# A change to a kernel

A Trainium2 kernel in raw Bass. Each change is traced through the code before it is run; then its result is given, and at the end why.

## The inputs

From the reference program:

~~~python
D_MODEL = 1024
BATCH = 1
SEQ = 1024
DEPTH = 2
DEC_BATCH = 1
DEC_SEQ = 32
PAST_LEN = 512
CHUNK = 64
QBLOCK = 128
HEAD_DIM = 64
ROPE_THETA = 10000.0
EPS = 1e-6
NEG = -1e30
A_HEADS = 4
A_KV_HEADS = 2
A_GROUP = A_HEADS // A_KV_HEADS
WINDOW = 128
B_HEADS = 4
B_SUB = HEAD_DIM // 2
C_HEADS = 4
C_NOPE = 64
C_ROPE = 32
C_QK = C_NOPE + C_ROPE
C_V = 64
C_Q_RANK = 256
C_KV_RANK = 128
M_HEADS = 4
N_MEM = 256
D_FF = 2816
CONV_W = 3
MIX_WIDTH = A_HEADS * HEAD_DIM + B_HEADS * HEAD_DIM + C_HEADS * C_V + M_HEADS * HEAD_DIM
IN_SIZES = (A_HEADS * HEAD_DIM, A_KV_HEADS * HEAD_DIM, A_KV_HEADS * HEAD_DIM,
            2 * B_HEADS * B_SUB, 2 * B_HEADS * B_SUB, B_HEADS * HEAD_DIM,
            C_Q_RANK, C_KV_RANK, C_ROPE, M_HEADS * HEAD_DIM)
IN_COLS = sum(IN_SIZES)
kernel_name = "hybrid_stream_encoder_step"
~~~

The reference program's inputs, by name, type and shape:

~~~text
x_prompt: float32 [1, 1024, 1024]
x_sample: float32 [1, 32, 1024]
cache_a_k: float32 [2, 1, 128, 2, 64]
cache_a_v: float32 [2, 1, 128, 2, 64]
cache_b_k: float32 [2, 1, 512, 8, 32]
cache_b_v: float32 [2, 1, 512, 4, 64]
cache_c_kv: float32 [2, 1, 512, 128]
cache_c_pe: float32 [2, 1, 512, 32]
cache_mem_k: float32 [2, 1, 256, 4, 64]
cache_mem_v: float32 [2, 1, 256, 4, 64]
state_conv: float32 [2, 1, 2, 5632]
mem_prompt: float32 [1, 256, 1024]
norm1_g: float32 [2, 1024]
w_in: float32 [2, 1024, 1952]
a_qn_g: float32 [2, 64]
a_kn_g: float32 [2, 64]
a_sinks: float32 [2, 4]
b_qn_g: float32 [2, 32]
b_kn_g: float32 [2, 32]
b_lambda: float32 [2, 4, 32]
b_subln_g: float32 [2, 64]
c_cq_g: float32 [2, 256]
c_ckv_g: float32 [2, 128]
c_wuq: float32 [2, 256, 384]
c_wukv: float32 [2, 128, 512]
c_qn_g: float32 [2, 96]
c_kn_g: float32 [2, 96]
m_norm_g: float32 [2, 1024]
m_wkv: float32 [2, 1024, 512]
m_qn_g: float32 [2, 64]
m_kn_g: float32 [2, 64]
w_o: float32 [2, 1024, 1024]
norm2_g: float32 [2, 1024]
f_win: float32 [2, 1024, 5632]
f_conv_w: float32 [2, 3, 5632]
f_conv_b: float32 [2, 5632]
f_wout: float32 [2, 2816, 1024]
~~~

## The kernel

This version passes the check below. Parts that the changes do not touch are left out, as marked.

~~~python
import concourse.bass as bass
from concourse import mybir
F32 = mybir.dt.float32
F32R = mybir.dt.float32r
ALU = mybir.AluOpType
ACT = mybir.ActivationFunctionType
AX = mybir.AxisListType
P = 128
DEPTH, D, SEQ, DEC, PAST = 2, 1024, 1024, 32, 512
KC = D // P
T = SEQ + DEC
PT_TILES = SEQ // P
TILES = PT_TILES + 1
BANDS, BAND = 3, T // 3
DFF = 2816
FC = DFF // P
# ... lines 17 to 19 left out
HD = 64
NMEM = 256
# ... lines 22 to 24 left out
def build_program(nc, I, O, consts):
# ... lines 26 to 29 left out
    R_X = R_H + 2 * KC * T * 4
    R_Q = R_X + KC * T * 4
    R_V = R_Q + KC * T * 4
    R_W = R_V + 13 * 256 * 4
    R_END = 229344
# ... lines 35 to 38 left out
        def take(self, name, shape, dtype=F32):
            n = 4
            for s in shape[1:]:
                n *= s
            names[0] += 1
            t = nc_alloc(f"{name}_{names[0]}", list(shape), dtype, offset=self.at)
            self.at += (n + 31) // 32 * 32
            assert self.at <= self.end, (name, self.at - self.end)
            return t
    rc = Region(R_C, R_H)
    ident = rc.take("ident", [P, P])
    mean_w = rc.take("mean_w", [P, P])
    head_mean_w = rc.take("head_mean_w", [P, P])
    rope = rc.take("rope", [P, TILES, ROPE_COLS])
    cols = rc.take("cols", [P, 3, P])
    eps_c = rc.take("eps_c", [P, 1])
    lam_c = rc.take("lam_c", [P, 2])
    neglam = rc.take("neglam", [P, 1])
    subln_c = rc.take("subln_c", [P, 1])
# ... lines 58 to 62 left out
    h_hi = rh.take("h_hi", [P, KC, T], F32R)
    h_lo = rh.take("h_lo", [P, KC, T], F32R)
# ... lines 65 to 74 left out
    v_big = Region(R_V, R_W).take("v_big", [P, 13, 256])
    sumsq = Region(R_V, R_W).take("sumsq", [P, T])
    v_am = Region(R_W, R_END).take("v_am", [P, 10 * 128])
    v_a = v_am[:, :].rearrange("p (t c) -> p t c", c=128)
    v_m = v_am[:, 0:1024].rearrange("p (t c) -> p t c", c=256)
    ckv_t = Region(R_W, R_END).take("ckv_t", [P, T])
    R_W2 = R_W + 5120
# ... lines 82 to 87 stand in the diff
        return all_sems[-1]
    class S:
# ... lines 90 to 93 left out
        small_loaded = sem("small_loaded")
        data_loaded0 = sem("data_loaded0")
        data_loaded1 = sem("data_loaded1")
        out0 = sem("out0")
        out1 = sem("out1")
        out2 = sem("out2")
        out3 = sem("out3")
        hi_done = sem("hi_done")
        lo_done = sem("lo_done")
        z_done = sem("z_done")
        z_copied = sem("z_copied")
        sq_done = sem("sq_done")
        ss_done = sem("ss_done")
        rt_done = sem("rt_done")
        dve_step = sem("dve_step")
        fin_done = sem("fin_done")
        tr_low = sem("tr_low")
# ... lines 111 to 113 left out
        tr_done = sem("tr_done")
        tr_copied = sem("tr_copied")
        v_out = sem("v_out")
        pool_step = sem("pool_step")
        s_done = sem("s_done")
# ... lines 119 to 126 stand in the diff
        norm_root = sem("norm_root")
        norm_inv = sem("norm_inv")
# ... lines 129 to 148 left out
        pv_done = sem("pv_done")
        o_copied = sem("o_copied")
# ... lines 151 to 163 left out
        h_ready = sem("h_ready")
# ... lines 165 to 168 left out
    def chain(eng, sem):
        count = [0]
        def link(ins):
            count[0] += 1
            ins.then_inc(sem, 1)
            eng.wait_ge(sem, count[0])
        return link
    def tile_rows(t):
        return P if t < PT_TILES else DEC
    def setup():
# ... lines 179 to 182 left out
        with nc.Block() as block:
            @block.gpsimd
            def _(pool):
                pool.memset(ident[:, :], 0.0).then_inc(S.pool_step, 1)
                pool.wait_ge(S.pool_step, 1)
                pool.affine_select(out=ident[:, :], in_=ident[:, :], compare_op=ALU.not_equal, fill=1.0, base=0,
                                   pattern=[[-1, P]], channel_multiplier=1).then_inc(S.pool_step, 1)
            @block.sync
            def _(sp):
                sp.dma_start(x_in[:, 0:PT_TILES, :], I["x_prompt"][0].rearrange("(t p) d -> p t d", p=P)).then_inc(S.data_loaded0, 16)
                sp.dma_start(x_in[0:DEC, PT_TILES, :], I["x_sample"][0]).then_inc(S.data_loaded1, 16)
                sp.dma_start(rope[:, 0:PT_TILES, :], consts["rope"].rearrange("(t p) c -> p t c", p=P)).then_inc(S.small_loaded, 16)
                sp.dma_start(rope[0:DEC, PT_TILES, :], consts["rope"][PAST:PAST + DEC, :]).then_inc(S.small_loaded, 16)
                sp.wait_ge(S.small_loaded, 32)
# ... lines 197 to 210 left out
            def _(act):
                for n, (k, g) in enumerate(groups):
                    act.wait_ge(S.tr_done, n + 1)
                    c = 512 if g < 2 else DEC
                    act.copy(x_t[:, k, 512 * g:512 * g + c], ps[:, n % 4, 0:c]).then_inc(S.tr_copied, 1)
                    if g == 2:
                        act.wait_ge(S.tr_copied, n + 1)
                        if k >= 2:
                            act.wait_ge(S.x_sq, k - 1)
                        act.activation(sq[:, k % 2, :], x_t[:, k, :], ACT.Square).then_inc(S.sq_done, 1)
            @block.vector
            def _(dve):
                dve.memset(mean_w[:, :], 1.0 / D)
                dve.memset(eps_c[:, :], EPS)
                dve.memset(head_mean_w[:, :], 0.0).then_inc(S.dve_step, 1)
                dve.wait_ge(S.dve_step, 1)
                dve.memset(head_mean_w[0:64, 0:64], 1.0 / HD)
                dve.memset(head_mean_w[64:128, 64:128], 1.0 / HD)
                add_squares(dve, sq)
# ... lines 230 to 249 left out
        def roots(self, act):
            for b in range(BANDS):
                act.wait_ge(S.norm_mean, b + 1)
                act.activation(self.root[:, b * BAND:(b + 1) * BAND], ps[:, self.banks[b], 0:BAND], ACT.Sqrt,
                               bias=eps_c[:, 0:1]).then_inc(S.norm_root, 1)
# ... lines 255 to 259 left out
        def high(self, act, k):
            act.wait_ge(S.norm_h, k + 1)
            act.copy(h_hi[:, k, :], self.h[:, k % 2, :]).then_inc(S.norm_hi, 1)
        def low(self, eng, k, sem):
            eng.wait_ge(S.norm_hi, k + 1)
            eng.wait_ge(S.norm_h, k + 1)
            eng.tensor_tensor(h_lo[:, k, :], self.h[:, k % 2, :], h_hi[:, k, :].bitcast(F32), ALU.subtract).then_inc(sem, 1)
# ... lines 267 to 423 left out
    def pieces_block(layer, pieces, start, loads=(), late_loads=(), norm=None, order=None, over_results=None, results_size=0):
# ... lines 425 to 524 left out
        with nc.Block() as block:
# ... lines 526 to 723 left out
                def high(g):
                    p, s = G[g]
                    if not p.splits:
                        return
                    if p.cached is None:
                        act.wait_ge(S.res_done, n_i[g] + 1)
                    elif s == 0 and late_loads:
                        act.wait_ge(S.data_loaded0, 16 * len(late_loads))
                    src, hi, lo = split_views(g)
                    act.copy(hi, src).then_inc(S.act_hi, 1)
# ... lines 734 to 750 left out
            def _(dve):
# ... lines 752 to 803 left out
                def results(g):
# ... lines 805 to 837 left out
                    ins.then_inc(S.res_done, 1)
                def low(g):
                    p, s = G[g]
                    if not p.splits:
                        return
                    dve.wait_ge(S.act_hi, f_i[g] + 1)
                    if p.normed:
                        dve.wait_ge(S.res_done, n_i[g] + 1)
                    elif s == 0 and late_loads:
                        dve.wait_ge(S.data_loaded0, 16 * len(late_loads))
                    src, hi, lo = split_views(g)
                    dve.tensor_tensor(lo, src, hi.bitcast(F32), ALU.subtract).then_inc(S.fin_done, 1)
                def low_turned(g):
                    if not G[g][0].after:
                        return
                    dve.wait_ge(S.tr_copied, tr_n[g] + 1)
                    src, hi, lo = after_views(g)
                    dve.tensor_tensor(lo, src, hi.bitcast(F32), ALU.subtract).then_inc(S.tr_low, 1)
# ... lines 856 to 865 left out
            def _(pool):
# ... lines 867 to 869 left out
                for i, g in enumerate(steps):
# ... lines 871 to 885 left out
                    pool.tensor_tensor(b[:, :, 16:32], x1, sin, ALU.mult).then_inc(S.pool_step, 1)
                    pool.wait_ge(S.pool_step, i + 1)
                    pool.tensor_tensor(z[:, :, p.hd - 32:p.hd], a, b, ALU.add).then_inc(S.pre_rotated, 1)
# ... lines 889 to 893 left out
    def frames(p_out, s_out, layer, pat="h d"):
        def f(t0, nt):
            if t0 < PT_TILES:
                return p_out[layer, 0, t0 * P:(t0 + nt) * P].rearrange(f"(t p) {pat} -> p t ({pat})", p=P) if pat != "c" else \
                    p_out[layer, 0, t0 * P:(t0 + nt) * P].rearrange("(t p) c -> p t c", p=P)
# ... lines 899 to 905 stand in the diff
        mx = w.take("mx", [P, 4])
# ... lines 907 to 914 stand in the diff
        def segs(j):
            jb = jobs[j]
            out = []
            for i in range(len(jb["heads"])):
# ... lines 919 to 933 left out
        first_group = [0]
        for j in pv_jobs:
# ... lines 936 to 941 stand in the diff
        def banks(j):
            return [j % 4] if short(j) else [2 * (j % 2), 2 * (j % 2) + 1]
# ... lines 944 to 950 left out
        with nc.Block() as block:
            @block.tensor
            def _(pe):
                def scores(j):
                    jb = jobs[j]
                    r, q0, k0, kn = jb["rows"], jb["q_col"], jb["k_col"], jb["keys"]
                    if before(j):
                        pe.wait_ge(S.exp_done, before(j))
                    for a, tiles in enumerate(jb["paired"]):
                        for m, (qt, kt) in enumerate(tiles):
                            for half in range(2):
                                rows = slice(64 * half, 64 * half + 64)
                                last = pe.matmul(ps[0:r, banks(j)[half], a * 256:a * 256 + kn], qt[rows, a, q0:q0 + r],
                                                 kt[rows, jb["k_blk"](a), k0:k0 + kn], start=(m == 0), stop=(m == len(tiles) - 1))
                    for i, h in enumerate([] if jb["paired"] else jb["heads"]):
                        for c in range(0, kn, 512):
# ... lines 967 to 969 left out
                            pairs = products(h)
                            for m, (qb, kb) in enumerate(pairs):
                                last = pe.matmul(out, q_st[0:nk, qb, q0:q0 + r], jb["k"][0:nk, jb["k_blk"] + kb, k0 + c:k0 + c + n],
                                                 start=(m == 0), stop=(m == len(pairs) - 1))
                    last.then_inc(S.s_done, 1)
# ... lines 975 to 981 stand in the diff
                        if g >= 2:
                            pe.wait_ge(S.pt_copied, g - 1)
                        for i, b in enumerate(grp):
                            _, _, col, kn = sg[b]
                            last = pe.transpose(ps[0:kn, 4 + g % 2, i * P:i * P + r], prob[0:r, j % 4, col:col + kn],
                                                ident[0:r, 0:r])
                        last.then_inc(S.pt_done, 1)
                def values(p):
                    j = pv_jobs[p]
                    r = jobs[j]["rows"]
                    pe.wait_ge(S.pt_copied, first_group[p + 1])
# ... lines 993 to 1001 stand in the diff
                            for i, blocks in zip(its, mine):
                                _, kt, _, kn = sg[blocks[m]]
                                hp = v_heads[i]
                                part = 64 * (hp[0] % 2)
                                last = pe.matmul(ps[part:part + 64, 6 + p % 2, two * P:two * P + r],
                                                 v_of(kt)[0:kn, 64 * hp[1]:64 * hp[1] + 64], pt[0:kn, p % 2, blocks[m], 0:r],
                                                 start=(m == 0), stop=(m == len(blocks) - 1))
                    last.then_inc(S.pv_done, 1)
# ... lines 1010 to 1022 left out
            def _(dve):
                link = chain(dve, S.dve_step)
                def slot(j):
                    return ps[0:jobs[j]["rows"], banks(j)[0]:banks(j)[-1] + 1, :].rearrange("p a b -> p (a b)")
                def maximum(j):
                    jb = jobs[j]
                    r, kn, nh = jb["rows"], jb["keys"], len(jb["heads"])
# ... lines 1030 to 1034 left out
                    if j >= 4:
                        dve.wait_ge(S.exp_done, j - 3)
                    if sinks and j >= 2:
                        dve.wait_ge(S.exp_done, j - 1)
                    if sinks:
                        link(dve.tensor_reduce(mx[0:r, 0:nh], v, AX.X, ALU.max, negate=True))
                        link(dve.tensor_tensor(nm[0:r, j % 4, 0:nh], mx[0:r, 0:nh], negsink[0:r, :], ALU.min))
                        dve.tensor_tensor(es[0:r, j % 2, :], sink[0:r, :], nm[0:r, j % 4, 0:nh], ALU.add).then_inc(S.nm_done, 1)
                    else:
                        dve.tensor_reduce(nm[0:r, j % 4, 0:nh], v, AX.X, ALU.max, negate=True).then_inc(S.nm_done, 1)
# ... lines 1045 to 1089 stand in the diff
                    while seen <= upto(j, 1):
                        maximum(seen)
                        seen += 1
# ... lines 1093 to 1100 left out
            def _(pool):
                for j in range(NJ):
                    r, kn, nh = jobs[j]["rows"], jobs[j]["keys"], len(jobs[j]["heads"])
                    if nh > 1:
                        pool.wait_ge(S.den_ready, j + 1)
                        v = prob[0:r, j % 4, :].rearrange("p (h c) -> p h c", c=256)[:, :, 0:kn]
                        pool.tensor_tensor(v, v, rden[0:r, j % 2, 0:nh].unsqueeze(2).broadcast_to([r, nh, kn]),
                                           ALU.mult).then_inc(S.p_ready, 1)
            @block.scalar
            def _(act):
                def exponent(j):
                    jb = jobs[j]
                    r, kn, nh = jb["rows"], jb["keys"], len(jb["heads"])
                    act.wait_ge(S.nm_done, j + 1)
                    if j >= 4:
                        if diff and j % 2 == 0:
# ... lines 1117 to 1122 stand in the diff
                        last = act.activation(prob[0:r, j % 4, col:col + kn], src, ACT.Exp, bias=nm[0:r, j % 4, i:i + 1],
                                              accum_out=rsum[0:r, j % 4, i:i + 1])
                    if sinks:
                        last = act.activation(es[0:r, j % 2, :], es[0:r, j % 2, :], ACT.Exp)
                    last.then_inc(S.exp_done, 1)
                def turned_copy(p):
                    j = pv_jobs[p]
                    r = jobs[j]["rows"]
                    sg = segs(j)
                    if p >= 2:
                        act.wait_ge(S.pv_done, p - 1)
                    for n, grp in enumerate(turn_groups(j)):
                        g = first_group[p] + n
                        act.wait_ge(S.pt_done, g + 1)
                        kn = sg[grp[0]][3]
                        act.copy(pt[0:kn, p % 2, grp[0]:grp[0] + len(grp), 0:r],
                                 ps[0:kn, 4 + g % 2, 0:len(grp) * P].rearrange("p (m c) -> p m c", c=P)[:, :, 0:r]
                                 ).then_inc(S.pt_copied, 1)
                exponent(0)
                p = 0
# ... lines 1143 to 1157 stand in the diff
                    for (row, nrow, col, ncol, src) in jb["out"]:
                        sp.dma_start(o_dram[row:row + nrow, col:col + ncol], src(osb[:, p % 4, :])).then_inc(o_sem[p % 4], 16)
                for q in range(min(4, NPV)):
                    sp.wait_ge(o_sem[q], 16 * sum(n_out(x) for x in range(q, NPV, 4)))
# ... lines 1162 to 1180 stand in the diff
        kh, kl = (ak_hi, ak_lo) if kind == "a" else (mk_hi, mk_lo)
        for t in range(TILES):
            prompt = t < PT_TILES
            r = tile_rows(t)
            masks = []
            if kind == "a":
                if prompt:
                    tile0, kn = max(t - 1, 0), P if t == 0 else 2 * P
                    masks = [(lower, kn - 64, kn)] + ([(upper, 0, 64)] if t else [])
                    k_col = tile0 * P
                else:
                    tile0, kn, k_col = PT_TILES, P + DEC, SEQ
                v_heads = [(h, h // 2) for h in range(4)]
            else:
                tile0, kn, k_col = (0 if prompt else 2), NMEM, (0 if prompt else NMEM)
                v_heads = [(h, h) for h in (0, 2, 1, 3)]
            out.append(dict(
                heads=[0, 1, 2, 3], rows=r, q_col=t * P, k=None, k_col=k_col, keys=kn, tile0=tile0, masks=masks, v_heads=v_heads,
# ... lines 1199 to 1227 left out
    def group_b(layer):
        vo = frames(O["p_b_v"], O["s_b_v"], layer)
        ko = frames(O["p_b_k"], O["s_b_k"], layer)
        k_s = Region(R_W + 24576, R_END).take("k_s", [P, 8, PAST + DEC], F32R)
# ... lines 1232 to 1237 left out
        bq = piece(PAIRS, w_col=COL["bq"], copies=zs_copy, zsw=256, H=8, hd=32, rope_half=16, gain=I["b_qn_g"][layer],
                   scale=32 ** -0.5, stack="hlhl", to=lambda t: (q_st, 0, t * P))
# ... lines 1240 to 1242 left out
        cached = piece([(t, 1, P) for t in range(4)], H=8, hd=32, cached=lambda s: kc[:, s, :].rearrange("p (h d) -> p h d", d=32),
                       stack="hhll", to=lambda t: (k_s, 0, t * P))
        order = [(p, s) for p in (bq, bk) for s in range(5)]
        for s in range(4):
            order += [(bv, s), (cached, s)]
# ... lines 1248 to 1255 stand in the diff
            a = t0 if t0 < PT_TILES else 9
            return slice(a, a + nt)
        def a_v_out(t0, nt, r):
            if t0 == PT_TILES - 2:
# ... lines 1260 to 1289 left out
    def group_c(layer):
        co = frames(O["p_c_kv"], O["s_c_kv"], layer, "c")
        po = frames(O["p_c_pe"], O["s_c_pe"], layer, "c")
        k_s = Region(R_W2, R_END).take("k_s", [P, 8, PAST + DEC], F32R)
# ... lines 1294 to 1306 left out
        q_up = piece(SINGLES, product=q_product, placed=lambda s: (cq, s // 2), zw=384, zsw=384, copies=zs_copy, H=4, hd=96,
                     rope_first=True, gain=I["c_qn_g"][layer], scale=96 ** -0.5, stack="after96",
                     to=lambda t: (q_st[:, 0::2, :], q_st[:, 1::2, :], t * P))
# ... lines 1310 to 1313 left out
        def keys(steps, latents, cpe_of, v_tile, placed, to):
# ... lines 1315 to 1334 left out
        order = [(cq, s) for s in range(5)]
        for s in range(5):
            order += [(q_up, 2 * s), (ckv, s)] + ([(q_up, 2 * s + 1)] if s < 4 else [])
        order += [(p, s) for p in pieces[3:] for s in range(len(p.steps))]
        pieces_block(layer, pieces, R_W2, order=order,
            loads=[(w_uq[:, :, :], I["c_wuq"][layer].rearrange("(k p) n -> p k n", p=P))],
# ... lines 1341 to 1348 stand in the diff
                last = pe.matmul(ps[:, s0 + b, 0:BAND], lh, rh_[:, b * BAND:(b + 1) * BAND],
# ... lines 1350 to 1372 stand in the diff
                wv = I["w_o"][layer].rearrange("(k p) n -> p k n", p=P)
                def load_w(m):
# ... lines 1375 to 1391 stand in the diff
                def split_w(m):
                    act.wait_ge(w_sem[m % 2], 16 * (m // 2 + 1))
# ... lines 1394 to 1425 stand in the diff
                    act.wait_ge(S.x_added, m + 1)
                    if m >= 2:
                        act.wait_ge(S.x_sq, m - 1)
                    act.activation(sq[:, m % 2, :], x_t[:, m, :], ACT.Square).then_inc(S.x_ready, 1)
            @block.vector
            def _(dve):
                def split_w(m):
# ... lines 1433 to 1467 stand in the diff
                    if m:
                        dve.wait_ge(S.x_sq, m)
                        dve.tensor_tensor(sumsq[:, :], sumsq[:, :], sq[:, m % 2, :], ALU.add).then_inc(S.x_sq, 1)
                    else:
                        dve.tensor_copy(sumsq[:, :], sq[:, 0, :]).then_inc(S.x_sq, 1)
                for m in range(KC):
# ... lines 1474 to 1476 left out
                    xm = x_t[:, m, :].rearrange("p (b c) -> p b c", c=BAND)
                    s0 = 3 * (m % 2)
                    dve.tensor_tensor(xm, ps[:, s0:s0 + 3, 0:BAND], xm, ALU.add).then_inc(S.x_added, 1)
# ... lines 1480 to 1517 stand in the diff
                    pe.wait_ge(S.x_added, m - 1)
                    for n, k in enumerate(order):
# ... lines 1520 to 1523 left out
    def ffn_block(layer):
# ... lines 1525 to 1544 left out
        def kind(i):
            return "first" if isinstance(i, int) and i == 0 else "later"
        def units(i):
# ... lines 1548 to 1569 left out
        with nc.Block() as block:
            @block.sync
            def _(sp):
                def load(i, j):
                    n, _, sg = number(i, j)
                    if not (isinstance(n, int) and n < 2):
                        sp.wait_ge(S.lo_done, n - 1)
# ... lines 1577 to 1582 left out
                    sp.dma_start(dst, src).then_inc(w_sem[sg], 16)
# ... lines 1584 to 1719 left out
                def high(i, par, j):
                    q = j // 2
                    act.wait_ge(S.prod_done, 2 * i + q + 1)
                    if not (isinstance(i, int) and i < 2):
                        act.wait_ge(S.down_done, 8 * (i - 1))
                    act.copy(act_hi[:, par, q, :], prod[:, :]).then_inc(S.act_hi, 1)
# ... lines 1726 to 1780 left out
                def low(i, par, j):
                    q = j // 2
                    dve.wait_ge(S.act_hi, 2 * i + q + 1)
                    dve.tensor_tensor(act_lo[:, par, q, :], prod[:, :], act_hi[:, par, q, :].bitcast(F32), ALU.subtract).then_inc(S.act_lo, 1)
# ... lines 1785 to 1831 left out
            def _(pe):
                for t in range(TILES):
                    r = tile_rows(t)
                    for g in range(2):
                        n = 2 * t + g
                        if n >= 4:
                            pe.wait_ge(S.tr_copied, n - 3)
                        for i in range(4):
                            last = pe.transpose(ps[0:r, n % 4, i * P:(i + 1) * P], x_t[:, 4 * g + i, t * P:t * P + r], ident[:, :])
                        last.then_inc(S.tr_done, 1)
            @block.scalar
            def _(act):
                for t in range(TILES):
                    r = tile_rows(t)
                    for g in range(2):
                        n = 2 * t + g
                        act.wait_ge(S.tr_done, n + 1)
                        if t >= 2 and g == 0:
                            act.wait_ge((S.out0, S.out1)[t % 2], 16 * (t // 2))
                        act.copy(yo[0:r, t % 2, g * 512:(g + 1) * 512], ps[0:r, n % 4, :]).then_inc(S.tr_copied, 1)
            @block.sync
            def _(sp):
                for t in range(TILES):
                    r = tile_rows(t)
                    sp.wait_ge(S.tr_copied, 2 * t + 2)
                    dst = O["y_prompt"][0, t * P:(t + 1) * P, :] if t < PT_TILES else O["y_sample"][0]
                    sp.dma_start(dst, yo[0:r, t % 2, :]).then_inc((S.out0, S.out1)[t % 2], 16)
                sp.wait_ge(S.out0, 16 * 5)
                sp.wait_ge(S.out1, 16 * 4)
# ... lines 1861 to 1892 left out
def kernel(**inputs):
# ... lines 1894 to 1898 left out
    arrays, ins, outs, consts = {}, {}, {}, {}
# ... lines 1900 to 1902 left out
        ins[name] = nc.dram_tensor(f"in_{name}", a.shape, _mybir.dt.from_np(a.dtype), kind="ExternalInput").ap()
    for name, a in zip(("rope", "lam"), _shape_constants()):
        arrays[f"const_{name}"] = a
        consts[name] = nc.dram_tensor(f"const_{name}", a.shape, _mybir.dt.float32, kind="ExternalInput").ap()
    for name, shape in _OUTS:
        outs[name] = nc.dram_tensor(f"out_{name}", shape, _mybir.dt.float32, kind="ExternalOutput").ap()
# ... lines 1909 to 1911 left out
~~~

## The check

Each version is built for the chip and then run in the instruction-level simulator with its race detector on. The run must end, and the outputs must be finite and agree with the reference within bounds. A version can fail by a data race, a semaphore race, a deadlock, NaN or inf, wrong values, a read of memory that it has not written, or a refusal by the build. The simulator fills memory that was never written with NaN and refuses most reads of bytes that still belong to an earlier tile.

## Change 1, to the kernel above

~~~diff
--- before.py
+++ after.py
@@ -82,6 +82,7 @@
     ps = nc.alloc_psum_tensor("ps", [P, 8, 512], F32)
     x_spill = nc.dram_tensor("x_spill", [P, KC * T], F32, kind="Internal").ap()
     o_dram = nc.dram_tensor("o_spill", [KC * P, T], F32, kind="Internal").ap()
+    o_tok_dram = nc.dram_tensor("o_tok_spill", [T, 512], F32, kind="Internal").ap()
     all_sems = []
     def sem(name):
         all_sems.append(nc.alloc_semaphore(name))
@@ -119,8 +120,6 @@
         nm_done = sem("nm_done")
         exp_done = sem("exp_done")
         p_ready = sem("p_ready")
-        map_den = sem("map_den")
-        map_scaled = sem("map_scaled")
         den_ready = sem("den_ready")
         pre_rotated = sem("pre_rotated")
         norm_mean = sem("norm_mean")
@@ -899,7 +898,7 @@
             o = s_out[layer, 0]
             return (o.rearrange(f"p {pat} -> p ({pat})") if pat != "c" else o).unsqueeze(1)
         return f
-    def attention_block(jobs, v_of, products, nk, start, pt_start=None, sinks=False, diff=False):
+    def attention_block(jobs, v_of, products, nk, start, pt_start=None, sinks=False, diff=False, tok=None):
         w = Region(start, R_END)
         prob = w.take("prob", [P, 4, 1024])
         pt = (w if pt_start is None else Region(pt_start, R_END)).take("pt", [P, 2, 9, P])
@@ -907,8 +906,9 @@
         nm = w.take("nm", [P, 4, 4])
         rsum = w.take("rsum", [P, 4, 4])
         es = w.take("es", [P, 2, 4])
-        rden = w.take("rden", [P, 2, 4])
+        rden = w.take("rden", [P, 4, 4])
         osb = w.take("osb", [P, 4, 2 * P])
+        one_head = tok is not None
         NJ = len(jobs)
         pv_jobs = [j for j in range(NJ) if not diff or j % 2 == 1]
         NPV = len(pv_jobs)
@@ -936,6 +936,17 @@
             first_group.append(first_group[-1] + len(turn_groups(j)))
         def n_out(p):
             return len(jobs[pv_jobs[p]]["out"])
+        def take_out(eng, p):
+            r = jobs[pv_jobs[p]]["rows"]
+            t, h = p // 4, p % 4
+            eng.wait_ge(S.pv_done, p + 1)
+            if h == 0 and t >= 4:
+                eng.wait_ge(o_sem[t % 4], 16 * (t // 4))
+            to, src, scale = osb[0:r, t % 4, 64 * h:64 * h + 64], ps[0:r, 6 + p % 2, 0:64], rden[0:r, p % 4, 0:1]
+            if diff:
+                eng.mul(to, src, scale).then_inc(S.o_copied, 1)
+            else:
+                eng.tensor_scalar(to, src, scale, None, ALU.mult).then_inc(S.o_copied, 1)
         o_sem = (S.out0, S.out1, S.out2, S.out3)
         def short(j):
             return len(jobs[j]["heads"]) == 1 and jobs[j]["keys"] <= 512
@@ -975,7 +986,10 @@
                 def turn(p):
                     j = pv_jobs[p]
                     r = jobs[j]["rows"]
-                    pe.wait_ge(S.p_ready, p + 1)
+                    if one_head and not diff:
+                        pe.wait_ge(S.exp_done, j + 1)
+                    else:
+                        pe.wait_ge(S.p_ready, p + 1)
                     sg = segs(j)
                     for n, grp in enumerate(turn_groups(j)):
                         g = first_group[p] + n
@@ -993,9 +1007,16 @@
                     if p >= 2:
                         pe.wait_ge(S.o_copied, p - 1)
                     sg = segs(j)
+                    if one_head:
+                        for n, (_, kt, _, kn) in enumerate(sg):
+                            vh = jobs[j]["v_head"]
+                            last = pe.matmul(ps[0:r, 6 + p % 2, 0:64], pt[0:kn, p % 2, n, 0:r],
+                                             v_of(kt)[0:kn, 64 * vh:64 * vh + 64], start=(n == 0), stop=(n == len(sg) - 1))
+                        last.then_inc(S.pv_done, 1)
+                        return
                     v_heads = jobs[j]["v_heads"]
-                    for two in (range(2) if len(v_heads) > 1 else range(1)):
-                        its = [i for i, hp in enumerate(v_heads) if hp[0] // 2 == two] if len(v_heads) > 1 else [0]
+                    for two in range(2):
+                        its = [i for i, hp in enumerate(v_heads) if hp[0] // 2 == two]
                         its.sort(key=lambda i: v_heads[i][0])
                         mine = [[n for n, x in enumerate(sg) if x[0] == i] for i in its]
                         for m in range(len(mine[0])):
@@ -1045,45 +1066,44 @@
                 def divide(j):
                     jb = jobs[j]
                     r, kn, nh = jb["rows"], jb["keys"], len(jb["heads"])
+                    if diff and j % 2 == 0:
+                        return
                     dve.wait_ge(S.exp_done, j + 1)
                     if sinks:
                         link(dve.tensor_tensor(rsum[0:r, j % 4, 0:nh], rsum[0:r, j % 4, 0:nh], es[0:r, j % 2, :], ALU.add))
-                    if diff and j % 2 == 0:
-                        if j:
-                            dve.wait_ge(S.map_scaled, j // 2)
-                        dve.reciprocal(rden[0:r, 0, 0:1], rsum[0:r, j % 4, 0:1]).then_inc(S.map_den, 1)
-                        return
                     if nh > 1:
                         if j >= 2:
                             dve.wait_ge(S.p_ready, j - 1)
                         dve.reciprocal(rden[0:r, j % 2, 0:nh], rsum[0:r, j % 4, 0:nh]).then_inc(S.den_ready, 1)
                         return
-                    pj = prob[0:r, j % 4, :]
+                    if not diff:
+                        if j >= 4:
+                            dve.wait_ge(S.o_copied, j - 3)
+                        dve.reciprocal(rden[0:r, j % 4, 0:1], rsum[0:r, j % 4, 0:1]).then_inc(S.den_ready, 1)
+                        dve.wait_ge(S.den_ready, j + 1)
+                        return
+                    q = j // 2
+                    first, second = prob[0:r, (j - 1) % 4, 0:kn], prob[0:r, j % 4, 0:kn]
+                    if q >= 4:
+                        dve.wait_ge(S.o_copied, q - 3)
+                    link(dve.reciprocal(rden[0:r, q % 4, 0:2].unsqueeze(2), rsum[0:r, (j - 1) % 4:(j - 1) % 4 + 2, 0:1]))
+                    link(dve.scalar_tensor_tensor(rden[0:r, q % 4, 2:3], rden[0:r, q % 4, 1:2], neglam[0:r, :],
+                                                  rsum[0:r, (j - 1) % 4, 0:1], ALU.mult, ALU.mult))
+                    dve.scalar_tensor_tensor(second, second, rden[0:r, q % 4, 2:3], first, ALU.mult, ALU.add).then_inc(S.p_ready, 1)
+                def out_copy(p):
                     if diff:
-                        link(dve.reciprocal(rden[0:r, 1, 0:1], rsum[0:r, j % 4, 0:1]))
-                        link(dve.tensor_tensor(rden[0:r, 1, 0:1], rden[0:r, 1, 0:1], neglam[0:r, :], ALU.mult))
-                        dve.wait_ge(S.map_scaled, j // 2 + 1)
-                        dve.scalar_tensor_tensor(pj[:, 0:kn], pj[:, 0:kn], rden[0:r, 1, 0:1], prob[0:r, (j - 1) % 4, 0:kn],
-                                                 ALU.mult, ALU.add).then_inc(S.p_ready, 1)
-                        dve.wait_ge(S.p_ready, j // 2 + 1)
                         return
-                    link(dve.reciprocal(rden[0:r, j % 2, 0:nh], rsum[0:r, j % 4, 0:nh]))
-                    dve.tensor_scalar(pj[:, 0:kn], pj[:, 0:kn], rden[0:r, j % 2, 0:1], None, ALU.mult).then_inc(S.p_ready, 1)
-                    dve.wait_ge(S.p_ready, j + 1)
-                def out_copy(p):
+                    if one_head:
+                        take_out(dve, p)
+                        return
                     jb = jobs[pv_jobs[p]]
                     r = jb["rows"]
                     dve.wait_ge(S.pv_done, p + 1)
                     if p >= 4:
                         dve.wait_ge(o_sem[p % 4], 16 * sum(n_out(x) for x in range(p % 4, p, 4)))
-                    nh = len(jb["heads"])
-                    if nh > 1:
-                        ins = dve.tensor_copy(osb[:, p % 4, :].rearrange("p (h c) -> p h c", c=P)[:, :, 0:r],
-                                              ps[:, 6 + p % 2, 0:2 * P].rearrange("p (h c) -> p h c", c=P)[:, :, 0:r])
-                    else:
-                        part = 64 * (jb["v_heads"][0][0] % 2)
-                        ins = dve.tensor_copy(osb[part:part + 64, p % 4, 0:r], ps[part:part + 64, 6 + p % 2, 0:r])
-                    ins.then_inc(S.o_copied, 1)
+                    dve.tensor_copy(osb[:, p % 4, :].rearrange("p (h c) -> p h c", c=P)[:, :, 0:r],
+                                    ps[:, 6 + p % 2, 0:2 * P].rearrange("p (h c) -> p h c", c=P)[:, :, 0:r]
+                                    ).then_inc(S.o_copied, 1)
                 seen = 0
                 p = 0
                 for j in range(NJ):
@@ -1117,6 +1137,8 @@
                             act.wait_ge(S.p_ready, (j - 4) // 2 + 1)
                         else:
                             act.wait_ge(S.pt_done, first_group[sum(1 for q in pv_jobs if q <= j - 4)])
+                        if one_head and not diff:
+                            act.wait_ge(S.den_ready, j - 3)
                     for i in range(nh):
                         col = i * 256
                         src = ps[0:r, banks(j)[0]:banks(j)[-1] + 1, :].rearrange("p a b -> p (a b)")[:, col:col + kn]
@@ -1143,15 +1165,24 @@
                 for j in range(NJ + 1):
                     if j + 1 < NJ:
                         exponent(j + 1)
-                    if diff and j < NJ and j % 2 == 0:
-                        r, kn = jobs[j]["rows"], jobs[j]["keys"]
-                        act.wait_ge(S.map_den, j // 2 + 1)
-                        act.mul(prob[0:r, j % 4, 0:kn], prob[0:r, j % 4, 0:kn], rden[0:r, 0, 0:1]).then_inc(S.map_scaled, 1)
                     if p < NPV and pv_jobs[p] == j - 1:
                         turned_copy(p)
+                        if diff and p >= 2:
+                            take_out(act, p - 2)
                         p += 1
+                if diff:
+                    for q in (NPV - 2, NPV - 1):
+                        take_out(act, q)
             @block.sync
             def _(sp):
+                if one_head:
+                    for t in range(TILES):
+                        r = tile_rows(t)
+                        sp.wait_ge(S.o_copied, 4 * t + 4)
+                        sp.dma_start(o_tok_dram[t * P:t * P + r, tok:tok + 256], osb[0:r, t % 4, :]).then_inc(o_sem[t % 4], 16)
+                    for q in range(4):
+                        sp.wait_ge(o_sem[q], 16 * len(range(q, TILES, 4)))
+                    return
                 for p in range(NPV):
                     jb = jobs[pv_jobs[p]]
                     sp.wait_ge(S.o_copied, p + 1)
@@ -1162,19 +1193,16 @@
         end_of_block()
     lower = slice(0, 64)
     upper = slice(64, P)
-    def single_jobs(n_heads, feat0, v_head, k_s):
+    def single_jobs(n_heads, v_head, k_s):
         out = []
         for t in range(TILES):
             for h in range(n_heads):
                 prompt = t < PT_TILES
                 r = tile_rows(t)
                 kn = (t + 1) * P if prompt else PAST + DEC
-                vh = v_head(h)
-                part = 64 * (vh % 2)
                 out.append(dict(
                     heads=[h], paired=[], rows=r, q_col=t * P, k=k_st if prompt else k_s, k_blk=0, k_col=0, keys=kn, tile0=0 if prompt else PT_TILES,
-                    masks=[(lower, kn - 64, kn)] if prompt else [], v_heads=[(vh, vh)],
-                    out=[(feat0 + vh * 64, 64, t * P, r, lambda o, part=part, r=r: o[part:part + 64, 0:r])]))
+                    masks=[(lower, kn - 64, kn)] if prompt else [], v_head=v_head(h)))
         return out
     def quad_jobs(feat0, kind):
         out = []
@@ -1248,8 +1276,8 @@
         pieces_block(layer, [bq, bk, bv, cached], R_W, order=order + [(bv, 4)], over_results=k_s, results_size=17408,
                      loads=[(v_big[:, 8:12, :], I["cache_b_v"][layer, 0].rearrange("(t p) h d -> p t (h d)", p=P))],
                      late_loads=[(kc[:, :, :], I["cache_b_k"][layer, 0].rearrange("(t p) h d -> p t (h d)", p=P))])
-        attention_block(single_jobs(8, 256, lambda h: h // 2, k_s), lambda kt: v_big[:, kt, :],
-                        lambda h: [(h, h)], P, R_W, pt_start=R_W + 24576 + 17408, diff=True)
+        attention_block(single_jobs(8, lambda h: h // 2, k_s), lambda kt: v_big[:, kt, :],
+                        lambda h: [(h, h)], P, R_W, pt_start=R_W + 24576 + 17408, diff=True, tok=0)
     def group_a(layer):
         kc = Region(R_W2 + 16384, R_END).take("kc", [P, P])
         def v_tiles(t0, nt):
@@ -1341,8 +1369,8 @@
             late_loads=[(w_ukv[:, :], I["c_wukv"][layer]),
                         (lat_in[:, :, :], I["cache_c_kv"][layer, 0].rearrange("(t p) c -> p t c", p=P)),
                         (cpe_s[:, :, :], I["cache_c_pe"][layer, 0].rearrange("(t p) c -> p t c", p=P))])
-        attention_block(single_jobs(4, 512, lambda h: h, k_s), lambda kt: v_big[:, kt, :],
-                        lambda h: [(2 * h, 2 * h), (2 * h, 2 * h + 1), (2 * h + 1, 2 * h)], 96, R_W2 + 17408)
+        attention_block(single_jobs(4, lambda h: h, k_s), lambda kt: v_big[:, kt, :],
+                        lambda h: [(2 * h, 2 * h), (2 * h, 2 * h + 1), (2 * h + 1, 2 * h)], 96, R_W2 + 17408, tok=256)
     def dense(pe, wh, wl, kidx, first_k, last_k, rhs_hi, rhs_lo, s0):
         for n, (lh, rh_) in enumerate(((wh, rhs_hi), (wh, rhs_lo), (wl, rhs_hi))):
             for b in range(BANDS):
@@ -1350,23 +1378,29 @@
                                  start=(first_k and n == 0), stop=(last_k and n == 2))
         return last
     def w_o_block(layer):
-        o_in = Region(R_Q, R_V).take("o_in", [P, KC, T])
+        o_in = Region(R_Q, R_V).take("o_in", [P, 4, T])
+        w = Region(R_Q + 16 * T, R_V)
+        b_sq = w.take("b_sq", [P, TILES, 256])
+        b_ss = w.take("b_ss", [P, TILES, 4])
+        b_rt = w.take("b_rt", [P, TILES, 4])
+        b_ri = w.take("b_ri", [P, TILES, 4])
         sq = Region(R_V + 4 * T, R_W).take("x_sq", [P, 2, T])
         w = Region(R_W, R_END)
-        rinv = w.take("o_rinv", [P, 2, T])
-        o_sq = w.take("o_sq", [P, T])
-        o_n = w.take("o_n", [P, T])
         stage = w.take("stage", [P, 2, KC, P])
         w_hi = w.take("w_hi", [P, 3, KC, P], F32R)
         w_lo = w.take("w_lo", [P, 3, KC, P], F32R)
-        loaded = [2, 3, 0, 1, 4, 5, 6, 7]
-        POOL_O = (2, 4)
-        def low_count(n):
-            return sum(1 for q in range(n + 1) if q not in POOL_O)
-        SUB_BANKS = ((6, 7, 5), (4, 3, 2))
-        order = [0, 1, 4, 5, 6, 7, 2, 3]
+        o_tok = w.take("o_tok", [P, TILES, 512])
+        order = [0, 1, 6, 7, 4, 5, 2, 3]
+        by_feature = [0, 1, 6, 7]
+        by_token = [4, 5, 2, 3]
+        units = [(k, part) for k in by_token for part in range(3)]
         w_sem = (S.w_loaded0, S.w_loaded1)
-        d_sem = (S.data_loaded0, S.data_loaded1, S.small_loaded, S.out1)
+        f_sem = (S.data_loaded0, S.data_loaded1, S.out1, S.out2)
+        b_parts = [(slice(0, P), slice(0, 4)), (slice(0, P), slice(4, PT_TILES)), (slice(0, DEC), slice(PT_TILES, TILES))]
+        def unit_columns(u):
+            k, part = units[u]
+            n = 512 if part < 2 else DEC
+            return k, slice(512 * part, 512 * part + n), ps[:, 6 + u % 2, 0:n]
         with nc.Block() as block:
             @block.sync
             def _(sp):
@@ -1375,17 +1409,23 @@
                     if m >= 2:
                         sp.wait_ge(S.act_lo, m - 1)
                     sp.dma_start(stage[:, m % 2, :, :], wv[:, :, m * P:(m + 1) * P]).then_inc(w_sem[m % 2], 16)
-                for n in range(4):
-                    k = loaded[2 * n]
-                    sp.dma_start(o_in[:, k:k + 2, :], o_dram[k * P:(k + 2) * P, :].rearrange("(k p) t -> p k t", p=P)
-                                 ).then_inc(d_sem[n], 16)
-                    if n == 0:
-                        load_w(0)
-                    if n == 2:
-                        load_w(1)
-                load_w(2)
+                def load_feature(i):
+                    k = by_feature[i]
+                    sp.dma_start(o_in[:, i, :], o_dram[k * P:(k + 1) * P, :]).then_inc(f_sem[i], 16)
+                def load_tokens(c, sem):
+                    sp.dma_start(o_tok[:, 0:PT_TILES, c:c + 256],
+                                 o_tok_dram[0:SEQ, c:c + 256].rearrange("(t p) c -> p t c", p=P)).then_inc(sem, 16)
+                    sp.dma_start(o_tok[0:DEC, PT_TILES, c:c + 256], o_tok_dram[SEQ:T, c:c + 256]).then_inc(sem, 16)
+                load_feature(0)
+                load_w(0)
+                load_feature(1)
+                load_w(1)
+                load_feature(2)
+                load_tokens(0, S.out3)
+                load_feature(3)
+                load_tokens(256, S.small_loaded)
                 sp.dma_start(x_t[:, :, :].rearrange("p k t -> p (k t)"), x_spill).then_inc(S.out0, 16)
-                for m in range(3, KC):
+                for m in range(2, KC):
                     load_w(m)
             @block.scalar
             def _(act):
@@ -1394,32 +1434,32 @@
                     if m >= 3:
                         act.wait_ge(S.down_done, m - 2)
                     act.copy(w_hi[:, m % 3, :, :], stage[:, m % 2, :, :]).then_inc(S.act_hi, 1)
-                def squares(q):
-                    act.wait_ge(d_sem[0], 16)
-                    if q:
-                        act.wait_ge(S.z_done, BANDS * q)
-                    act.activation(o_sq[:, :], o_in[:, 2 + q, :], ACT.Square).then_inc(S.sq_done, 1)
-                def roots(q):
-                    for b in range(BANDS):
-                        act.wait_ge(S.z_done, BANDS * q + b + 1)
-                        act.activation(rinv[:, q, b * BAND:(b + 1) * BAND], ps[:, SUB_BANKS[q][b], 0:BAND], ACT.Sqrt,
-                                       bias=eps_c[:, 0:1]).then_inc(S.rt_done, 1)
-                squares(0)
+                def high(i):
+                    act.wait_ge(f_sem[i], 16)
+                    act.copy(h_hi[:, by_feature[i], :], o_in[:, i, :]).then_inc(S.hi_done, 1)
+                def unit_high(u):
+                    k, c, src = unit_columns(u)
+                    act.wait_ge(S.tr_done, u + 1)
+                    if k < 4:
+                        act.mul(h_hi[:, k, c], src, subln_c[:, 0:1]).then_inc(S.tr_copied, 1)
+                    else:
+                        act.copy(h_hi[:, k, c], src).then_inc(S.tr_copied, 1)
+                high(0)
                 split_w(0)
-                roots(0)
-                squares(1)
-                roots(1)
-                for n, k in enumerate(order):
-                    act.wait_ge(d_sem[loaded.index(k) // 2], 16)
-                    src = o_in[:, k, :]
-                    if k in (2, 3):
-                        act.wait_ge(S.h_ready, k - 1)
-                        src = o_n[:, :]
-                    act.copy(h_hi[:, k, :], src).then_inc(S.hi_done, 1)
-                    if n == 1:
-                        split_w(1)
-                    if n == 5:
-                        split_w(2)
+                high(1)
+                split_w(1)
+                high(2)
+                act.wait_ge(S.out3, 32)
+                for rows, tiles in b_parts:
+                    act.activation(b_sq[rows, tiles, :], o_tok[rows, tiles, 0:256], ACT.Square).then_inc(S.sq_done, 1)
+                high(3)
+                act.wait_ge(S.ss_done, 3)
+                act.activation(b_rt[:, :, :], b_ss[:, :, :], ACT.Sqrt, scale=1.0 / HD, bias=eps_c[:, 0:1]).then_inc(S.rt_done, 1)
+                for u in range(6):
+                    unit_high(u)
+                split_w(2)
+                for u in range(6, 12):
+                    unit_high(u)
                 for m in range(KC):
                     if m + 3 < KC:
                         split_w(m + 3)
@@ -1433,35 +1473,44 @@
                     dve.wait_ge(S.act_hi, m + 1)
                     dve.tensor_tensor(w_lo[:, m % 3, :, :], stage[:, m % 2, :, :], w_hi[:, m % 3, :, :].bitcast(F32),
                                       ALU.subtract).then_inc(S.act_lo, 1)
-                def inverse(q):
-                    dve.wait_ge(S.rt_done, BANDS * (q + 1))
-                    dve.reciprocal(rinv[:, q, :], rinv[:, q, :]).then_inc(S.ss_done, 1)
-                def sub_normed(q):
-                    dve.wait_ge(S.ss_done, q + 1)
-                    if q:
-                        dve.wait_ge(S.hi_done, order.index(2) + 1)
-                        dve.wait_ge(S.lo_done, low_count(order.index(2)))
-                    dve.scalar_tensor_tensor(o_n[:, :], o_in[:, 2 + q, :], subln_c[:, 0:1], rinv[:, q, :],
-                                             ALU.mult, ALU.mult).then_inc(S.h_ready, 1)
+                def low(i):
+                    k = by_feature[i]
+                    dve.wait_ge(S.hi_done, i + 1)
+                    dve.tensor_tensor(h_lo[:, k, :], o_in[:, i, :], h_hi[:, k, :].bitcast(F32), ALU.subtract).then_inc(S.lo_done, 1)
+                def unit_low(u):
+                    k, c, src = unit_columns(u)
+                    dve.wait_ge(S.tr_copied, u + 1)
+                    if k < 4:
+                        dve.scalar_tensor_tensor(h_lo[:, k, c], src, subln_c[:, 0:1], h_hi[:, k, c].bitcast(F32),
+                                                 ALU.mult, ALU.subtract).then_inc(S.tr_low, 1)
+                    else:
+                        dve.tensor_tensor(h_lo[:, k, c], src, h_hi[:, k, c].bitcast(F32), ALU.subtract).then_inc(S.tr_low, 1)
+                dve.memset(b_ss[:, PT_TILES, :], 1.0).then_inc(S.dve_step, 1)
+                dve.wait_ge(S.dve_step, 1)
+                low(0)
                 split_w(0)
-                for n, k in enumerate(order):
-                    if n == 4:
-                        inverse(0)
-                    if k == 2:
-                        sub_normed(0)
-                        dve.wait_ge(S.h_ready, 1)
-                    if k == 3:
-                        inverse(1)
-                        sub_normed(1)
-                        dve.wait_ge(S.h_ready, 2)
-                    if n not in POOL_O:
-                        dve.wait_ge(S.hi_done, n + 1)
-                        dve.tensor_tensor(h_lo[:, k, :], o_n[:, :] if k in (2, 3) else o_in[:, k, :],
-                                          h_hi[:, k, :].bitcast(F32), ALU.subtract).then_inc(S.lo_done, 1)
-                    if n == 1:
-                        split_w(1)
-                    if n == 5:
-                        split_w(2)
+                low(1)
+                split_w(1)
+                low(2)
+                for n, (rows, tiles) in enumerate(b_parts):
+                    dve.wait_ge(S.sq_done, n + 1)
+                    dve.tensor_reduce(b_ss[rows, tiles, :], b_sq[rows, tiles, :].rearrange("p t (h c) -> p t h c", c=HD),
+                                      AX.X, ALU.add).then_inc(S.ss_done, 1)
+                low(3)
+                dve.wait_ge(S.rt_done, 1)
+                dve.reciprocal(b_ri[:, :, :], b_rt[:, :, :]).then_inc(S.dve_step, 1)
+                dve.wait_ge(S.dve_step, 2)
+                for rows, tiles in b_parts:
+                    nt = tiles.stop - tiles.start
+                    n = rows.stop
+                    v = o_tok[rows, tiles, 0:256].rearrange("p t (h c) -> p t h c", c=HD)
+                    dve.tensor_tensor(v, v, b_ri[rows, tiles, :].unsqueeze(3).broadcast_to([n, nt, 4, HD]),
+                                      ALU.mult).then_inc(S.h_ready, 1)
+                for u in range(6):
+                    unit_low(u)
+                split_w(2)
+                for u in range(6, 12):
+                    unit_low(u)
                 dve.wait_ge(S.out0, 16)
                 def add_sq(m):
                     dve.wait_ge(S.x_ready, m + 1)
@@ -1480,38 +1529,42 @@
                     if m:
                         add_sq(m - 1)
                 add_sq(KC - 1)
-            @block.gpsimd
-            def _(pool):
-                for n in POOL_O:
-                    k = order[n]
-                    pool.wait_ge(S.hi_done, n + 1)
-                    pool.tensor_tensor(h_lo[:, k, :], o_in[:, k, :], h_hi[:, k, :].bitcast(F32), ALU.subtract).then_inc(S.pool_step, 1)
             @block.tensor
             def _(pe):
-                def sub_norm(q):
-                    pe.wait_ge(S.sq_done, q + 1)
-                    for b in range(BANDS):
-                        pe.matmul(ps[:, SUB_BANKS[q][b], 0:BAND], head_mean_w[:, :], o_sq[:, b * BAND:(b + 1) * BAND],
-                                  start=True, stop=True).then_inc(S.z_done, 1)
                 def chunk(m, n, k):
                     return dense(pe, w_hi[:, m % 3, k, :], w_lo[:, m % 3, k, :], k, n == 0, n == KC - 1,
                                  h_hi[:, k, :], h_lo[:, k, :], 3 * (m % 2))
-                sub_norm(0)
-                sub_norm(1)
-                pe.wait_ge(S.rt_done, 2 * BANDS)
+                def turn_unit(u):
+                    k, part = units[u]
+                    if k < 4:
+                        pe.wait_ge(S.h_ready, part + 1)
+                    else:
+                        pe.wait_ge(S.small_loaded, 32)
+                    if u >= 2:
+                        pe.wait_ge(S.tr_low, u - 1)
+                    c = (k - 2) * P
+                    for t in (range(4 * part, 4 * part + 4) if part < 2 else [PT_TILES]):
+                        r = tile_rows(t)
+                        last = pe.transpose(ps[:, 6 + u % 2, (t % 4) * P:(t % 4) * P + r], o_tok[0:r, t, c:c + P], ident[0:r, 0:r])
+                    last.then_inc(S.tr_done, 1)
                 for n, k in enumerate(order):
-                    if n in POOL_O:
-                        pe.wait_ge(S.pool_step, POOL_O.index(n) + 1)
+                    if k in by_feature:
+                        pe.wait_ge(S.lo_done, n + 1)
                     else:
-                        pe.wait_ge(S.lo_done, low_count(n))
+                        pe.wait_ge(S.tr_low, 3 * (n - 3))
                     if n == 0:
                         pe.wait_ge(S.act_lo, 1)
                     first = chunk(0, n, k)
                     if n == KC - 1:
                         first.then_inc(S.down_done, 1)
+                    if 3 <= n < 7:
+                        turn_unit(3 * (n - 3))
+                        turn_unit(3 * (n - 3) + 1)
                     if n == 0:
                         pe.wait_ge(S.act_lo, 2)
                     second = chunk(1, n, k)
+                    if 3 <= n < 7:
+                        turn_unit(3 * (n - 3) + 2)
                 second.then_inc(S.down_done, 1)
                 for m in range(2, KC):
                     pe.wait_ge(S.act_lo, m + 1)
~~~

### Trace

1. Hunks in order.
- DRAM `o_tok_dram` [1056,512] is added. Semaphores `map_den` and `map_scaled` go.
- `attention_block` gains `tok`. `rden` becomes [P,4,4], and `take_out` is new.
- PE `turn` waits on `exp_done` for group C. `values` writes token-major [r,64] into bank 6+p%2.
- DVE `divide` and `out_copy` are rewritten. ACT gains a `den_ready` wait and does `take_out` when `diff`. SP stores one row block per tile.
- `single_jobs` drops `out` and `v_heads`, and its callers pass tok=0 and tok=256.
- `w_o_block` gets new tiles, loads, splits, token normalisation and 12 transpose units in banks 6 and 7. Its Pool block goes.

2. Difference arithmetic. For odd j, `rden[...,0:2]` holds 1/s0 and 1/s1, from input slots (j-1)%4 = 0 or 2 and the next, so the slice stays inside four. Both sides are [r,2,1]. Column 2 is neglam·s0/s1. The combination gives e0 + e1·neglam·s0/s1, and `take_out` multiplies by 1/s0, giving e0/s0 + neglam·e1/s1. Each dependent DVE step follows a `link`. The value is right.

3. Are `prob` and `rsum` slots reused too early when `diff`? Exponent(4) waits `p_ready` ≥ 1, the combination at j=1 that reads slots 0 and 1. Exponent(5) waits for `pt_done` of pair 0, which follows that `p_ready`. The removed in-place multiply on ACT needed `map_den`. Nothing now writes e0 except the exponent, and `divide(1)` waits `exp_done` ≥ 2, which covers both maps.

4. Same question for group C. Exponent(4) waits `pt_done` of job 0 for `prob`, and the new `act.wait_ge(S.den_ready, j - 3)` asks 1, the reciprocal that read `rsum` slot 0. `turn(p)` waits `exp_done` j+1, enough because DVE no longer writes `prob`. At j=35 the wait is 32, divide(31). These are exact.

5. Does the `rden` ring hold, and can it lock?
- For `diff`, q=4 waits `o_copied` ≥ 1. On ACT, `take_out(0)` follows `turned_copy(2)` at loop j=6, before exponent(8). `divide(9)` already waits for exponent(9), later on the same queue, so that wait adds no cycle.
- For C, `divide(4)` waits for `take_out(0)` on DVE itself. The placement of `out_copy` is in unprinted lines 1093 to 1100. A lag of four or more jobs would lock. The printed two-deep PSUM ring, `pe.wait_ge(S.o_copied, p - 1)`, makes a short lag natural, but this stays open.

6. ACT's added `take_out(p - 2)` waits `pv_done` ≥ p-1. `turned_copy(p)` just before it has already waited for exactly that value. At the end NPV=36, and outputs 34 and 35 follow all turned copies. The PE needs output 33 for values(35), and it was taken after `turned_copy(35)`. No loop closes there.

7. `values`: stationary pt[0:kn, p%2, n, 0:r] and moving v[0:kn, 64] give [r,64] in one bank. Banks 6 and 7 alternate, and values(2) waits for output 0. With one head per job, n matches the block index used by `turned_copy`. The sample has v tiles 8 to 12, within 13. PSUM is read by ACT for B and DVE for C, both permitted. ACT and PE use opposite banks unless `o_copied` orders them.

8. Output ring: 36 outputs are 9 tiles × 4 heads. Tile 4, head 0 waits `o_sem[0]` ≥ 16, the sole transfer of tile 0. Tile 8 waits 32. SP waits 4t+4, finally 36. Final waits are 48, 32, 32, 32, matching 3, 2, 2, 2 transfers. SP sends only 32 rows for tile 8.

9. Space. R_Q: `o_in` 16896, `b_sq` 9216, three of 160, total 26592 under 33792. R_W in w_o: 8192 + 12288 + 12288 + 18432 = 51200. Group C attention already reached R_W+5120+17408+16384+9216+4096 plus small tiles, about 52450, so w_o fits beneath it. `rden` adds 32 bytes; the exact slack against R_END needs the unprinted R_H.

10. w_o loads: each `f_sem` gets one transfer (16), while `out3` and `small_loaded` get two each and are waited at 32, the full count. The Trainium skill's DMA page warns that an intermediate count proves nothing about which bytes landed; no partial count is used here. `load_w(2)` waits `act_lo` ≥ 1, after both readers of stage slot 0.

11. Token normalisation. Tile 8 covers only 32 rows of `b_sq`; does the full-width Sqrt read unwritten bytes? `dve.memset(b_ss[:, PT_TILES, :], 1.0)` covers all 128 rows, DVE waits for it, and the reductions then write rows 0 to 31. ACT waits `ss_done` ≥ 3, after the memset. Scale 1/64 plus EPS equals the old mean. The multiply on `o_tok` follows three `sq_done` increments, so ACT's reads are over. The broadcast pattern has three free dims beside the partition. Rows 32 and up of tile 8 of `o_tok` are untouched by every consumer.

12. Transposes. Units run k=4,5,2,3 with parts 0,1,2. Columns (k-2)·128 give 256 and 384 for C, 0 and 128 for B, matching tok. Part 2 uses t=8, offset 0, 32 columns. u0, u1 are free; u2 waits `tr_low` ≥ 1; u11 waits 10. ACT reads unit u, and DVE reads the same bank only after `tr_copied` u+1. ACT's next unit is in the other bank. That matters because the Trainium skill's PSUM page makes even two reads in one bank and quadrant a collision. Dense uses banks 0 to 5.

13. PE order 0,1,6,7,4,5,2,3: n=0 to 3 wait `lo_done` 1 to 4. Units 0 to 2 issue at n=3; n=4 waits `tr_low` 3; n=7 waits 12 after units 9 to 11 issued at n=6. Could `split_w(2)` hold this up? It needs stage load 2, which needs only `act_lo` 1. ACT and DVE both place it between units 5 and 6, while PE needs slot 2 only afterwards. ACT's `ss_done` wait is met by DVE before `low(3)`, and DVE's `rt_done` wait by ACT after `high(3)`. There is no cycle.

14. Low part for B: (src·subln) − h_hi against h_hi = src·subln rounded, consistent. With Pool's shares removed, `lo_done` counts only the four feature blocks, and every PE wait was renumbered to match.

15. Weighing. No printed fault was found. The riskiest new access is the rewrite of `rden` against delayed outputs. `dve.wait_ge(S.o_copied, q - 3)` and its C twin close the race, while the C twin's progress depends on an unprinted `out_copy` placement. Small residual risks are that deadlock and the unprinted slack. The forecast is a pass.

Verdict before the run: it passes the check (chance of passing: 84 in 100).

### Result

The version passed the check. It also gave the right result on a Trainium2 chip.

## Why change 1 passed

A near version failed with a data race:

~~~text
RaceCondition: Single-core race (core 0)
WRITE(rden_149_8489) without proper synchronization with prior op READ(rden_149_8489) which is DVE instruction #868, but this WRITE is only synchronized with DVE instructions through #867.
Prior Instruction I-9323 : DVE TensorScalarPtr wait:S[pv_done]>=11 out=[dt.float32@osb_150_8490_set+640:[[1024, 128], [1, 64]]] in=[dt.float32@ps_set+3072:[[4096, 128], [1, 64]], dt.float32@rden_149_8489_set+8:[[16, 128], [1, 1]]] op0=AluOpType.mult reverse0=False op1=AluOpType.bypass reverse1=False apply_transpose=False is_tensor_scalar_addr=False is_scalar_tensor_tensor=False is_tensor_tensor_scan=False negate_second_output=False  update:S[o_copied]++1
[cut]
~~~

From that version to this one:

~~~diff
--- before.py
+++ after.py
@@ -1078,4 +1078,6 @@
                         return
                     if not diff:
+                        if j >= 4:
+                            dve.wait_ge(S.o_copied, j - 3)
                         dve.reciprocal(rden[0:r, j % 4, 0:1], rsum[0:r, j % 4, 0:1]).then_inc(S.den_ready, 1)
                         dve.wait_ge(S.den_ready, j + 1)
~~~

In group C the scale moved from `prob` to the output, so DVE now reads `rden` late, in `take_out`. The reciprocal for job j reuses slot `j % 4`, last read by the output of job j-4. Both run on DVE, but queue order is not treated as completion. The line that keeps it right is `dve.wait_ge(S.o_copied, j - 3)`: job j-4's output raises `o_copied` to j-3.

The near version lacked only that wait and its `if j >= 4`. Its message names a read with `pv_done` >= 11, so output p=10. The offsets agree: `rden` +8 is slot 2, `osb` +640 is slot 2 with head 2, and `ps` +3072 is bank 6. The next writer of slot 2 is the reciprocal at j=14, likely the unnamed WRITE. It was ordered only through DVE #867, one short of the read #868. With the line it waits for `o_copied` >= 11, which is exactly that read's increment.

The message supplies the rule: on the Vector engine, a write over bytes that an earlier instruction on the same engine reads needs that read's completion. The Vector page measures same-engine read-after-write, not this direction. Before the change the only reader was the in-place `tensor_scalar` on `prob`, followed by `dve.wait_ge(S.p_ready, j + 1)`. The difference branch has its own `dve.wait_ge(S.o_copied, q - 3)`.

The trace in hindsight. The forecast was right. Step 5 decided it, asking whether the `rden` ring holds, and step 15 named the C twin of `dve.wait_ge(S.o_copied, q - 3)` as what closes the race. The near version's message confirms that choice. Step 5 left the placement of `out_copy` open because its lines are left out, and step 9 left the slack against `R_END` open. The pass settles both: the build had room and the C wait did not lock. Step 5 spent most of its words on a lock.

To carry over. When a scale is moved from an early in-place multiply to a delayed output copy, recheck the ring that holds the scale: each overwrite must wait for the completion of the delayed read of that slot, even when both are on the Vector engine.
